# A change to a kernel

A Trainium2 kernel in Tile. Each change is traced through the code before it is run; then its result is given, and at the end why.

## The inputs

From the reference program:

~~~python
D_MODEL = 2048
BATCH = 1
SEQ = 512
DEPTH = 1
CHUNK = 64
PLE_DIM = 256
EPS = 1e-6
A_HEADS = 8
A_HEAD_DIM = 128
A_WIDTH = A_HEADS * A_HEAD_DIM
IDX_HEADS = 16
IDX_DIM = 64
TOPK_MAX = 256
R_HEADS = 8
R_KEY_DIM = 128
R_VAL_DIM = 128
R_WIDTH = R_HEADS * R_VAL_DIM
ROPE_BASE = 10000.0
N_BUCKETS = 32
MAX_DISTANCE = 128
SPLITS = (A_WIDTH, A_WIDTH, A_WIDTH, A_WIDTH,
          IDX_HEADS * IDX_DIM, IDX_DIM, IDX_HEADS,
          R_HEADS * R_KEY_DIM, R_HEADS * R_KEY_DIM,
          R_WIDTH, R_WIDTH,
          D_MODEL, D_MODEL)
IN_WIDTH = int(sum(SPLITS))
SPLIT_POINTS = tuple(int(s) for s in np.cumsum(SPLITS)[:-1])
kernel_name = 'hybrid_dsa_retention_gated_block'
_drawn_inputs = setup_inputs
def setup_inputs(seed: int = 0) -> dict:
    key = jax.random.key(seed)
    ks = jax.random.split(key, 14)
    f32 = jnp.float32
    x = jax.random.normal(ks[0], (BATCH, SEQ, D_MODEL), f32)
    p = jax.random.normal(ks[1], (DEPTH, BATCH, SEQ, PLE_DIM), f32)
    offsets = jax.random.randint(ks[2], (BATCH, 1), 0, 64) * CHUNK
    positions = (offsets + jnp.arange(SEQ)[None, :]).astype(jnp.int32)
    w_in = jax.random.normal(ks[3], (DEPTH, D_MODEL, IN_WIDTH), f32) * D_MODEL ** -0.5
    norm_gain = 1.0 + 0.02 * jax.random.normal(ks[4], (DEPTH, D_MODEL), f32)
    w_a_out = jax.random.normal(ks[5], (DEPTH, A_WIDTH, D_MODEL), f32) * A_WIDTH ** -0.5
    w_b_out = jax.random.normal(ks[6], (DEPTH, R_WIDTH, D_MODEL), f32) * R_WIDTH ** -0.5
    w_o = jax.random.normal(ks[7], (DEPTH, D_MODEL, D_MODEL), f32) * D_MODEL ** -0.5
    ret_gn_gain = 1.0 + 0.02 * jax.random.normal(ks[8], (DEPTH, R_WIDTH), f32)
    w_ple = jax.random.normal(ks[9], (DEPTH, PLE_DIM, D_MODEL), f32) * PLE_DIM ** -0.5
    w_ple_gate = jax.random.normal(ks[10], (DEPTH, D_MODEL, D_MODEL), f32) * D_MODEL ** -0.5
    rel_bias = 0.5 * jax.random.normal(ks[11], (N_BUCKETS, A_HEADS), f32)
    final_gain = 1.0 + 0.02 * jax.random.normal(ks[12], (D_MODEL,), f32)
    return {'x': x, 'p': p, 'positions': positions, 'w_in': w_in, 'norm_gain': norm_gain,
            'w_a_out': w_a_out, 'w_b_out': w_b_out, 'w_o': w_o, 'ret_gn_gain': ret_gn_gain,
            'w_ple': w_ple, 'w_ple_gate': w_ple_gate, 'rel_bias': rel_bias,
            'final_gain': final_gain}
def setup_inputs(seed=0):
    import zlib
    import numpy as np
    out = dict(_drawn_inputs(seed))
    spreads = {}
    factors = {'norm_gain': 4.383, 'ret_gn_gain': 8.0, 'rel_bias': 3.247, 'final_gain': 2.908}
    for name, (base, spread) in spreads.items():
        noise = np.random.default_rng([zlib.crc32(name.encode()), seed]).standard_normal(out[name].shape)
        drawn = base * np.exp(spread * noise) if base else spread * noise
        out[name] = __import__('jax').numpy.asarray(drawn.astype(out[name].dtype))
    for name, factor in factors.items():
        out[name] = (out[name] * factor).astype(out[name].dtype)
    return out
~~~

## The kernel

This version passes the check below. Parts that the changes do not touch are left out, as marked.

~~~python
import collections
import contextlib
import heapq
import math
import concourse.bass as bass
import concourse.tile as tile
from concourse import mybir
from concourse.expressions import RuntimeValue
F32 = mybir.dt.float32
F32R = mybir.dt.float32r
BF = mybir.dt.bfloat16
F16 = mybir.dt.float16
# ... lines 13 to 16 left out
L = 512
# ... lines 18 to 20 left out
NT = L // 128
# ... lines 22 to 33 left out
    fast = False
# ... lines 35 to 39 left out
    fast = True
# ... lines 41 to 53 left out
def block_kernel(tc, flag, cfg, xT, pT, posb, posq, w_in, w_v, w_r0, w_r1, w_ik, w_a, w_b, w_o, w_ple, w_gate,
# ... lines 55 to 57 left out
    fast = cfg.fast
    un_x, un_a, un_m, un_r, un_p = (1.0 / (cfg.w * v) for v in (cfg.x, cfg.a, cfg.m, cfg.r, cfg.p))
    with contextlib.ExitStack() as ctx:
        cp = ctx.enter_context(tc.tile_pool(name="consts", bufs=1))
        up = ctx.enter_context(tc.tile_pool(name="slots", bufs=cfg.u_bufs))
# ... lines 63 to 76 left out
        def P(name):
            return pp.tile([128, L], F32, name=name, tag="p")
# ... lines 79 to 83 left out
        def tok(t):
            return slice(128 * t, 128 * t + 128)
# ... lines 86 to 91 left out
        columns = [0]
        def column(n=1):
            c = slice(columns[0], columns[0] + n)
# ... lines 95 to 115 left out
        state = {"raw": 0, "split": 0, "rate": BG_RATE, "hold": False, "owed": False, "banks": False, "turn": False}
        in_raws, in_big, added = set(), set(), set()
        def raw(src, k0, nk, cols, plus=None):
            raws.append((src, k0, nk, cols, plus))
            return len(raws) - 1
        def block(src, chunks, cols=128):
            ids, k0 = [], 0
            for nk in chunks:
                ids.append(len(units))
                units.append((raw(src, k0, nk, cols), None, nk, cols))
                k0 += nk
            return ids
        def block_pair(s1, s2):
# ... lines 129 to 132 left out
            for r, plus in ((t, b11), (w11, b12), (w21, None), (w22, None), (t, w21), (t, None), (w11, None)):
                units.append((r, plus, 8, 128))
            return list(range(first, first + 7))
        def block_wide_pair(s1, s2):
# ... lines 137 to 142 left out
            for r, plus in ((t, (s1, 0)), (w11, None), (w21, None), (w22, None), (t, (s1, 8)), (t, None), (s, None)):
                units.extend((r[n], plus and (plus[0], plus[1] + k), 2, 512) for n, k in enumerate(ks))
# ... lines 145 to 147 left out
        def add_block(r, b):
            src, k0 = b
            _, _, nk, cols, _ = raws[r]
# ... lines 151 to 201 left out
        todo = collections.deque()
# ... lines 203 to 211 left out
        def step():
# ... lines 213 to 215 left out
            f = todo.popleft() if todo else None
# ... lines 217 to 222 left out
        def drain():
            while todo or soon:
# ... lines 225 to 227 left out
        def gemms(jobs, ahead=None, order=None, each=None, apart=0):
            pss = [P(j[4]) for j in jobs]
# ... lines 230 to 232 left out
            for s in order:
                if s < apart:
# ... lines 235 to 237 left out
                    for term in range(3):
                        for ps, seq, (_, w, parts, c, _) in zip(pss, seqs, jobs):
# ... lines 240 to 245 left out
                for ps, seq, (_, w, parts, c, _) in zip(pss, seqs, jobs):
# ... lines 247 to 259 left out
            return pss
        ALL = slice(0, L)
        def gemm(ids, parts, name, c=ALL, order=None, each=None):
            return gemms([(ids, slice(0, 128), parts, c, name)], order=order, each=each)[0]
        LO, HI = slice(0, 256), slice(256, 512)
        PRODUCTS = ("s3", "a11", "a12", "s4", "s2", "a22", "s1")
        RUNS = [(n, part) for part, ns in enumerate(((0, 1), (0, 1), (2, 3), (2, 3, 4), (4, 5), (5, 6), (6,)))
                for n in ns]
        RUNS = [(n, part % 2) for n, part in RUNS]
        SPLIT_AT = {0: 3, 2: 4, 3: 4, 4: 5, 7: 6, 8: 7, 10: 8, 12: 9}
        LOAD_AT = (0, 2, 4, 6, 8, 10, 12)
        def gemm_pair(ids, X, done, late=False, turned=False):
            p, v, q, r = (P("ps_" + n) for n in ("p", "v", "q", "r"))
# ... lines 273 to 307 left out
            banks = (v, p, q, r, p, v, p)
            runs = [(n, part, range(8)) for n, part in RUNS]
            if late:
                runs[0:4] = [(n, part, ks) for ks in (range(7), (7,)) for n, part, _ in runs[0:4]]
            ended = [0] * 7
            count = 0
            for at, (n, part, ks) in enumerate(runs):
                at = max(at - 4, 0) if late else at
                i, o = ids[n], banks[n]
# ... lines 317 to 320 left out
                if waiting and state["banks"] and 4 <= at <= 9:
# ... lines 322 to 324 left out
                for k in ks:
# ... lines 326 to 328 left out
                    for j, (co, src) in enumerate(moving):
# ... lines 330 to 336 left out
        def combos(lo, hi, name, keep=None, by=1.0, checked=False):
# ... lines 338 to 348 left out
            def sums(k):
# ... lines 350 to 355 left out
            def one(k, i):
# ... lines 357 to 359 left out
                elif i == 1:
                    sums(k)
# ... lines 362 to 400 left out
        u_rv = [block(w, (2,) * 8, n) for w, n in zip((w_r0, w_r1), RV)]
        u_av = block_wide_pair(w_v[0], w_v[1])
        u_r, u_g = [], []
        for h in range(NH):
            u_r.append(block_pair(col(RQ, h), col(RK, h)))
            for n in (2 * h, 2 * h + 1):
                g, m = ((GB, 2 * n), (GA, 2 * n - 16))[n >= 8]
                u_g.append(block_pair(col(g, m), col(g, m + 1)))
# ... lines 409 to 432 left out
        for k in range(KT):
            if k in (1, 2, 3, 4, 5, 7, 9, 11, 13, 15):
                load_to(state["raw"] + 1)
            if k < 10:
                t = U("xk")
                sp.dma_start(t, xT[:, k, :])
                xs.append(t)
# ... lines 440 to 461 left out
        ps_w = P("ps_warm")
# ... lines 463 to 465 left out
        def x_split(k):
# ... lines 467 to 470 left out
            hparts.append((h, l))
        def rstd_nat(name, ts=range(NT)):
            ps = P("ps_ms")
            for t in ts:
                pe.matmul(ps[:, t:t + 1], acc[0][:, tok(t)], ones[:, 0:1], start=True, stop=True)
            r = cp.tile([128, NT], F32, name=name)
            c = slice(ts[0], ts[-1] + 1)
# ... lines 478 to 480 left out
        def bcast(r, name, ts=range(NT)):
            ps = P("ps_bc")
            n = slice(ts[0], ts[-1] + 1)
# ... lines 484 to 486 left out
            for t in ts:
                for i, v in enumerate((rh, rl)):
                    pe.matmul(ps[:, tok(t)], v[:, t:t + 1].to_broadcast([128, 128]), identr, start=(i == 0), stop=(i == 1))
            o = U(name)
            c = slice(128 * ts[0], 128 * ts[-1] + 128)
# ... lines 492 to 503 left out
        for k in range(2, KT):
            todo.append(lambda k=k: x_split(k))
            if k == 2:
                todo.extend([None] * 3)
            else:
                todo.extend([None, None if k % 2 else lambda k=k: rms_acc(xs[k // 2 - 2], k // 2 - 2)] + [None] * (k < 6))
        for k in range(6, KT):
            todo.extend([lambda k=k: rms_acc(xs[k], k), None])
        ps_ikw, *ps_iqs = gemms([(u_ik, slice(0, 128), hparts, ALL, "ps_ikw")]
                                 + [(u_ik, slice(a, a + 128), hparts, slice(128, L), "ps_iq") for a in (128, 256, 384)], 2, apart=1)
        def iq_split(ps):
            if fast:
# ... lines 516 to 519 left out
                for l, h, o, i in ((ta, ta, slice(64, 128), slice(0, 64)), (tz, tz, slice(0, 64), slice(64, 128))):
# ... lines 521 to 530 left out
        R = {}
        kraw = U("kraw")
        act.activation(kraw, ps_ikw, AF.Copy, scale=un_x)
        ix = [iq_split(ps) for ps in ps_iqs[0:2]] + [[]]
        later(12, lambda i=ix[2]: i.extend(iq_split(ps_iqs[2])))
        def f_sum():
            dve.tensor_add(acc[0], acc[0], acc[1])
        def f_rnat():
            R["nat"] = rstd_nat("r_nat")
            acc[0] = acc[1] = None
            r2w = cp.tile([128, NT], F32, name="r2w")
            dve.tensor_mul(r2w, R["nat"], R["nat"])
            dve.tensor_scalar(r2w, r2w, 2.0 ** -5, None, op0=OP.mult)
            R["r2w"] = r2w
            if fast:
                R["natx"] = cp.tile([128, NT], F32, name="natx")
                dve.tensor_scalar(R["natx"], R["nat"], un_x, None, op0=OP.mult)
                rms = column(NT)
                dve.reciprocal(rms, R["nat"])
                dve.tensor_scalar(rms, rms, 64.0, None, op0=OP.mult)
                dve.tensor_scalar(column(NT), R["nat"], 4.0, None, op0=OP.mult)
                dve.tensor_copy(column(KT), ng)
                dve.tensor_scalar(gn, gn, cfg.a, None, op0=OP.mult)
            else:
                R["natx"] = R["nat"]
        wq = cp.tile([128, NT, 16], F32, name="wq")
        def f_keys1():
            ps = P("ps_kn")
            for t in range(NT):
                pe.transpose(ps[:, tok(t)], kraw[:, tok(t)], ident)
# ... lines 561 to 563 left out
            for t in range(NT):
                c = slice(128 * t, 128 * t + 64)
                dve.tensor_scalar(kn[:, c], ps[:, c], R["nat"][:, t:t + 1], None, op0=OP.mult)
                dve.tensor_scalar(wq[:, t, :], ps[:, 128 * t + 64:128 * t + 80], R["r2w"][:, t:t + 1], None,
# ... lines 568 to 570 left out
            R["pkn"] = ps
# ... lines 572 to 574 left out
            R["k"] = kn, kmv, krs
        def f_keys2():
            kn, kmv, krs = R["k"]
            kd = U("kd")
            for t in range(NT):
                c = slice(128 * t, 128 * t + 64)
# ... lines 581 to 583 left out
            R["kd"] = kd
        def f_values():
            v = U("rvx")
            for t in range(NT):
                act.activation(v[:, 48 * t:48 * t + 48], R["pkn"][:, 128 * t + 80:128 * t + 128], AF.Copy,
                               scale=R["nat"][:, t:t + 1])
# ... lines 590 to 595 left out
        def f_keys3():
            ps = P("ps_kT")
            for t in range(NT):
                pe.transpose(ps[:, tok(t)], R["kd"][:, tok(t)], ident)
            if fast:
                ikh, ikl = pair(U("ik"))
                act.activation(ikh, ps, AF.Copy, scale=INDEX_K)
                low_part(ikl, ps, ikh, INDEX_K, True)
            else:
                ikh = U("ikh", F32R)
                ikl = U("ikl", F32R)
                act.activation(ikh, ps, AF.Copy)
                dve.tensor_sub(ikl, ps, ikh.bitcast(F32))
            R["ik"] = ikh, ikl
        relf = U("relf")
        thr = cp.tile([128, 128], F32, name="thr")
        d2 = cp.tile([128, 2, 32], F16, name="d2")
        d_back = cp.tile([128, 1], F32, name="d_back")
        def f_bcast():
            R["b"] = bcast(R["nat"], "r_b")[0]
        def f_pos():
            rel_i = U("rel_i", I32)
            pool.tensor_tensor(rel_i, pos_i, pos_i[:, 0:1].to_broadcast([128, L]), op=OP.subtract)
            dve.tensor_copy(relf, rel_i)
            pool.tensor_tensor(posq_i, posq_i, pos_i[:, 0:1].to_broadcast([128, 128]), op=OP.subtract)
            dve.tensor_copy(thr, posq_i)
            dve.tensor_scalar(thr, thr, tb[:, 64:65], -1.0, op0=OP.add, op1=OP.mult)
            dl = R["dl"] = cp.tile([128, 32], F32, name="dl")
            dve.scalar_tensor_tensor(dl, tb[:, 32:64], tb[:, 65:66], tb[:, 0:32], op0=OP.mult, op1=OP.add)
            da = U("da")[:, 0:32]
            dve.scalar_tensor_tensor(da, dl, -1.0, dl, op0=OP.mult, op1=OP.max)
            d8 = R["d8"] = S("d8", 8)
            dve.max(d8, da)
        def f_table1():
            R["pd"] = P("ps_d")
            pe.matmul(R["pd"][:, 0:128], R["d8"][:, 0:1].to_broadcast([128, 128]), ident, start=True, stop=True)
        def f_table2():
            d8, dl = R["d8"], R["dl"]
            dve.max(d8, R["pd"][:, 0:128])
            e = cp.tile([128, 1], F32, name="d_exp")
            dve.tensor_scalar(e.bitcast(I32), d8[:, 0:1].bitcast(I32), 0x7F800000, None, op0=OP.bitwise_and)
            dve.tensor_scalar(e, e, 2.0 ** -100, None, op0=OP.max)
            up_to = cp.tile([128, 1], F32, name="d_up")
            dve.tensor_scalar(up_to.bitcast(I32), e.bitcast(I32), -1.0, 268.0 * 2 ** 23, op0=OP.mult, op1=OP.add)
            dve.tensor_scalar(d_back.bitcast(I32), e.bitcast(I32), 1.0, (-5.0 if fast else -15.0) * 2 ** 23, op0=OP.mult, op1=OP.add)
            if fast:
                dve.tensor_copy(column(), e)
            dve.tensor_scalar(dl, dl, up_to, None, op0=OP.mult)
            dve.tensor_copy(d2[:, 0, :], dl)
            dve.tensor_sub(dl, dl, d2[:, 0, :])
            dve.tensor_copy(d2[:, 1, :], dl)
        def f_rope1():
            ang = U("ang")
            dve.tensor_copy(ang, pos_i)
            dve.tensor_scalar(ang, ang, invf, None, op0=OP.mult)
            kk = U("kk")
            dve.tensor_scalar(kk, ang, TWO_PI_INV, ROUND, op0=OP.mult, op1=OP.add)
            dve.tensor_scalar(kk, kk, ROUND, None, op0=OP.subtract)
            R["ang"], R["kk"] = ang, kk
        def f_turns(i):
            ang = R["ang"]
            for c in (PI_A, PI_B, PI_C, PI_D)[2 * i:2 * i + 2]:
                dve.scalar_tensor_tensor(ang, R["kk"], -c, ang, op0=OP.mult, op1=OP.add)
            if i:
                dve.tensor_scalar(ang, ang, PI_CLAMP, -PI_CLAMP, op0=OP.min, op1=OP.max)
        def f_rope2():
            ang = R["ang"]
            st = U("st")
            act.activation(st, ang, AF.Sin)
            dve.scalar_tensor_tensor(ang, ang, -1.0, ang, op0=OP.mult, op1=OP.max)
            ct = U("ct")
            act.activation(ct, ang, AF.Sin, scale=-1.0, bias=halfpi)
            dve.tensor_scalar(st[0:64, :], st[0:64, :], -un_x, None, op0=OP.mult)
            if fast:
                dve.tensor_scalar(st[64:128, :], st[64:128, :], un_x, None, op0=OP.mult)
                dve.tensor_scalar(ct, ct, un_x, None, op0=OP.mult)
            R["ct"], R["st"] = ct, st
        rd = dp.tile([2, NT, 128, L], F32, name="rd")
        act.activation(identr, ident, AF.Copy)
        N3 = [None] * 3
        todo.extend(N3 * 2 + [f_sum] + N3 * 3 + [f_rnat] + N3 * 3 + [f_bcast, None, f_keys1] + N3 * 3 + [f_keys2] + N3 * 2 + [f_keys3] + N3 + [f_values] + N3)
        later(80, f_pos)
        later(88, f_table1)
        later(92, f_table2)
        later(96, f_rope1)
# ... lines 681 to 693 stand in the diff
                R["isc"] = B("isc")
            a = R["isc"][:, IOFF[t]:IOFF[t] + ln]
            if n == 0:
# ... lines 697 to 705 stand in the diff
        x_away = [(n, k) for k in range(cfg.x_away) for n in PRODUCTS[4:]]
        hd = dp.tile([len(x_away), 128, L], F32, name="hd") if x_away else None
        x_at = {nk: hd[i] for i, nk in enumerate(x_away)}
        xn = {}
        def xn_load(k):
            for i in (k, k + 8):
                xn[i] = U("xn")
                sp.dma_start(xn[i], xT[:, i, :])
        def xn_norm(k):
            for i in (k, k + 8):
                dve.scalar_tensor_tensor(xn[i], xn[i], ng[:, i:i + 1], R["b"], op0=OP.mult, op1=OP.mult)
        Xh, h_step = combos(lambda k: xn[k], lambda k: xn[k + 8], "h", lambda n, k: x_at.get((n, k)))
        def x_steps(k):
            load = [lambda: xn_load(k + 1)] if k < 7 else []
            return load + [lambda: xn_norm(k)] + [lambda i=i: h_step(k, i) for i in range(X_STEPS)]
        for m in range(3):
            index_tile(m, ix[m])
        for m in range(3, 8):
            ix = iq_split(gemm(u_iq[m], hparts, "ps_iq", slice(128, L)))
            index_tile(m, ix)
        mneg = cp.tile([128, 1280], BF, name="mneg")
        def f_masks():
            for t in range(1, NT):
                o = IOFF[t] + 128 * t + 64
                dve.memset(R["isc"][0:64, o:o + 64], -3.2e38)
            dve.memset(mneg[:, 0:128], 0.0)
            dve.memset(mneg[0:64, 64:128], NEG)
        todo.append(f_masks)
        state["rate"] = BG_RATES[0]
        def topk_round(t, last):
            a = R["isc"][:, IOFF[t]:IOFF[t] + 128 * (t + 1)]
            m8 = S("m8", 8)
            dve.max(m8, a)
            dve.match_replace(out=a, in_to_replace=m8, in_values=a, imm_value=-3.39e38)
            if last:
                dve.tensor_scalar(mneg[:, TOFF[t]:TOFF[t] + 128 * (t + 1)], a, -3.3e38, NEG,
                                  op0=OP.is_gt, op1=OP.mult)
        scr = dp.tile([NH, 128, 1280], F32, name="scr")
        bias_e = {}
        def bias_mask(b, i, big):
            t, gs = b
            ln = 128 * (t + 1)
            per = 1024 // ln
            if i == 0:
                if big:
                    t2 = bp.tile([128, 2560], F16, name="mk", tag="b")
                    bias_e[b] = [t2[:, 0:1024], t2[:, 1024:2048]]
                else:
                    bias_e[b] = []
            if i % per == 0 and not big:
                bias_e[b].append(up.tile([128, 1024], F16, name="mk2", tag="u"))
            q = 4 * gs[i // 4] + i % 4
            act.activation(bias_e[b][i // per][:, ln * (i % per):ln * (i % per + 1)], relf[:, :ln], AF.Sign,
                           bias=thr[:, q:q + 1])
        def bias_mm(b):
            t, gs = b
            ln = 128 * (t + 1)
            mk = bias_e.pop(b)
            per = 1024 // ln
            ps = P("ps_bias")
            for n in range(len(gs)):
                for i in range(2):
                    for j in range(4):
                        m = 4 * n + j
                        pe.matmul(ps[32 * j:32 * j + 32, ln * n:ln * n + ln], d2[:, i, :], mk[m // per][:, ln * (m % per):ln * (m % per + 1)],
                                  start=(i == 0), stop=(i == 1), tile_position=(0, 32 * j))
            return ps
        def bias_out(b, ps):
            t, gs = b
            ln = 128 * (t + 1)
            e = U("bev")
            act.activation(e[:, :ln * len(gs)], ps[:, :ln * len(gs)], AF.Copy, scale=d_back)
            for n, g in enumerate(gs):
                dst = bass.AP(tensor=scr.tensor, offset=scr.offset + 16 * (g % 8) * 1280 + TOFF[t],
                              ap=[[1280, 16], [128 * 1280, NH], [1, ln]])
                later(14 + 4 * n, lambda dst=dst, n=n: pool.dma_start(out=dst, in_=e[:, ln * n:ln * n + ln]))
        def bias_banks(banks):
            for b, ps in [(b, bias_mm(b)) for b in banks]:
                bias_out(b, ps)
        def topk_halves(r, t):
            a = R["isc"][:, IOFF[t]:IOFF[t] + 128 * (t + 1)]
            m8 = []
            def largest():
                m8.append(S("m8", 8))
# ... lines 790 to 798 left out
        for r in range(16):
            for t in range(1, NT):
                f = lambda r=r, t=t: topk_round(t, r == 15)
                halves[f] = topk_halves(r, t)
                rounds.append(f)
        bg.append(lambda: xn_load(0))
        for k in range(8):
            bg.extend(x_steps(k))
        bg.extend([lambda: None] * 3)
        bg.extend(rounds)
        n_behind = [-len(bg)]
        if not fast:
            bg.append(lambda: state.update(rate=BG_RATES[3]))
        banks = [(t, tuple(range(8 * t + g, 8 * t + g + n))) for t, n in reversed(tuple(enumerate((4, 2, 1, 1))))
                 for g in range(0, 8, n)]
        for n in range(0, len(banks), 4):
            run = banks[n:n + 4]
            bg.extend([lambda b=b, i=i, j=j: bias_mask(b, i, j > 1 and not fast) for j, b in enumerate(run)
                       for i in range(4 * len(b[1]))])
            bg.append(lambda run=run: waiting.append(run))
# ... lines 819 to 835 left out
        def values(ids, n, each=lambda s: None):
            pss = [P("ps_vn") for _ in range(NT)]
            seq = ksteps(ids)
            for s, (i, k) in enumerate(seq):
# ... lines 840 to 844 left out
                for t in range(NT):
                    o = pss[t][:, 0:n]
                    pe.matmul(o, a[:, tok(t)], h[:, k], start=(s == 0), stop=False)
                    pe.matmul(o, a[:, tok(t)], l[:, k], start=False, stop=False)
                    pe.matmul(o, b[:, tok(t)], h[:, k], start=False, stop=(s == KT - 1))
                    step()
                each(s)
            return pss
        def normal(ps, t, n):
            v = U("rv")
            act.activation(v[:, 0:n], ps[:, 0:n], AF.Copy, scale=R["natx"][:, t:t + 1])
# ... lines 856 to 858 left out
        def retention(h):
            hc = slice(128 * (h % 4), 128 * (h % 4) + 128)
# ... lines 861 to 865 left out
            ct, st = R["ct"], R["st"]
# ... lines 867 to 886 left out
            def scores():
                ps = E["ps"] = P("ps_rs")
                for t in range(NT):
                    pe.matmul(ps[:, tok(t)], E[1][:, tok(t)], E[0][:, tok(t)], start=True, stop=True)
            def decay():
                at = E["at"] = U("at")
                dve.tensor_mul(at.rearrange("p (t q) -> p t q", t=NT), E["ps"].rearrange("p (t q) -> p t q", t=NT),
                               dect[:, None, 0:128].to_broadcast([128, NT, 128]))
            def keys(i):
                if i == 0:
                    ps = E["pk"] = P("ps_t")
                    for t in range(3):
                        pe.transpose(ps[:, tok(t)], E[1][:, tok(t)], ident)
# ... lines 900 to 902 left out
            def states(i):
                if i == 0:
                    ps = E["ps"] = P("ps_kv")
                    for t in range(3):
                        pe.matmul(ps[:, tok(t)], E["kn"][:, tok(t)], rv[:, tok(t)], start=True, stop=True)
# ... lines 908 to 910 left out
                else:
                    for t in (1, 2):
                        dve.scalar_tensor_tensor(E["s"][:, tok(t)], E["s"][:, tok(t - 1)], g128, E["ps"][:, tok(t)],
                                                 op0=OP.mult, op1=OP.add)
            def values_out(t):
                if t == 0:
                    E["py"] = P("ps_y")
                    E["st"] = S("gst", 24)
                    E["mv"] = S("gmv", 8)
                o = E["py"][:, tok(t)]
                pe.matmul(o, E["at"][:, tok(t)], rv[:, tok(t)], start=True, stop=(t == 0))
                if t:
                    pe.matmul(o, E["qt"][:, tok(t - 1)], E["s"][:, tok(t - 1)], start=False, stop=True)
            def norm():
                st, mv, py = E["st"], E["mv"], E["py"]
                for t in range(NT):
                    dve.bn_stats(st[:, 6 * t:6 * t + 6], py[:, tok(t)])
# ... lines 928 to 933 left out
            def scale():
                mv, rs = E["mv"], E["rs"]
                yn = U("yn")
                for t in range(NT):
                    dve.tensor_scalar(yn[:, tok(t)], E["py"][:, tok(t)], mv[:, 2 * t:2 * t + 1], rs[:, t:t + 1],
# ... lines 939 to 950 left out
            steps += [(n, lambda i=i: states(i)) for i, n in enumerate((42, 44, 46))]
# ... lines 952 to 961 left out
        for i in range(2):
# ... lines 963 to 967 left out
            for t, ps in enumerate(values(u_rv[i], RV[i], each)):
# ... lines 969 to 997 left out
        def values_pair(ids):
            banks = {}
            E = {}
            def copy(n, b):
                E[n] = [U(n) for _ in range(2)]
                for j in range(2):
                    act.activation(E[n][j], banks[b][j], AF.Copy)
            def out(f, b, n, i, half, at=(0, 0), *rest):
                for j in range(2):
                    later(at[j], lambda j=j: value_out(i, 2 * half + j, f, banks[b][j], E[n][j], *(rest or ((2, 3, 10),))))
            def last():
                copy("e3", "p")
                for f, b, n, half, at in ((dve.tensor_sub, "p", "pv", 1, (2, 6)), (dve.tensor_add, "r", "e3", 0, (10, 16))):
                    for j in range(2):
                        low = LAST_LOWS[2 * half + j] - at[j]
                        later(at[j], lambda f=f, b=b, n=n, half=half, j=j, low=low: value_out(
                            1, 2 * half + j, f, banks[b][j], E[n][j], (6, low, low + 13) if fast else (6, 9, 22), True))
# ... lines 1015 to 1022 left out
            for n, b in enumerate("vpqrpvp"):
                if b not in banks:
                    banks[b] = [P("ps_v" + b) for _ in range(2)]
                seq = ksteps(ids[n])
                for s, (i, k) in enumerate(seq):
# ... lines 1028 to 1033 left out
                    for j in range(2):
                        a, c = x[:, tok(j)], x[:, tok(2 + j)]
                        o = banks[b][j]
# ... lines 1037 to 1051 left out
        def gate_pair(ids, finish):
            if state["banks"]:
# ... lines 1054 to 1070 left out
        if fast:
            while len(bg) > n_behind[0]:
                late_rounds.extend(halves[bg.popleft()])
# ... lines 1074 to 1089 left out
        state["banks"] = True
        for n, u in enumerate(u_rz):
# ... lines 1092 to 1118 left out
        def attention_head(h):
            hc = slice(128 * (h % 4), 128 * (h % 4) + 128)
            E = {}
            mx = S("mx", 4)
            sums = S("sums", 4)
# ... lines 1124 to 1133 left out
            def values_load(i):
                if h % 4 == 0:
# ... lines 1136 to 1138 left out
                    av.append(t)
                    sp.dma_start(t.bitcast(F32) if i < 6 and not fast else t, vd[h // 4, i])
                if fast and i == NT - 1:
                    E["v"] = tuple(zip(*(pair(t) for t in av)))
# ... lines 1143 to 1146 left out
            def logits(t):
                ln = 128 * (t + 1)
                ps = P("ps_l")
                if t or fast:
                    three(ps[:, :ln], E["aqs"], E["aks"], tok(t), slice(0, ln))
                else:
                    pe.matmul(ps[:, :ln], E["aq"][:, tok(t)], E["ak"][:, 0:ln], start=True, stop=True)
                lg = E["bm"][:, TOFF[t]:TOFF[t] + ln]
                dve.tensor_tensor_reduce(out=lg, in0=ps[:, :ln], in1=lg, scale=1.0, scalar=-3e38,
                                         op0=OP.add, op1=OP.max, accum_out=mx[:, t:t + 1])
            def exps():
# ... lines 1158 to 1160 left out
                for t in range(NT):
                    lg = E["bm"][:, TOFF[t]:TOFF[t] + 128 * (t + 1)]
                    act.activation(lg, lg, AF.Exp, bias=nm[:, t:t + 1], scale=by, accum_out=sums[:, t:t + 1])
            def normalize():
                ri = S("ri", 4)
                dve.reciprocal(ri, sums)
# ... lines 1167 to 1169 left out
            def turn(i):
                ps = E["pt", i] = P("ps_pt")
                js = [(0, t) for t in range(4)] if i == 0 else [(1, 1), (1, 2), (1, 3), (3, 3)] if i == 1 \
                    else [(2, 2), (2, 3)]
                for n, (j, t) in enumerate(js):
                    pe.transpose(ps[:, tok(n)], E["bm"][:, TOFF[t] + 128 * j:TOFF[t] + 128 * j + 128], ident)
# ... lines 1176 to 1191 left out
            def low(i):
                n = (512, 384, 256)[i]
                c = slice(JOFF[i], JOFF[i] + n)
# ... lines 1195 to 1203 left out
            def outs(n):
                if n == 0:
                    E["po"] = P("ps_o")
# ... lines 1207 to 1219 left out
            def gate(i):
# ... lines 1221 to 1225 left out
                else:
                    aparts.append(split(E["z"], "a", gain=cfg.a))
            steps = [(-18, loads)] + [(-5, lambda: parts("aq")), (-4, lambda: parts("ak"))] * (not fast) + [(1, mask)]
            steps += [(2 * i, lambda i=i: values_load(i)) for i in range(NT if fast else 7)]
            steps += [(n, lambda t=t: logits(t)) for t, n in enumerate((6, 7, 8, 9))]
            steps += [(10, exps), (13, normalize), (15, lambda: gate(0))]
            steps += [(19, lambda i=i: turn(i)) for i in range(3)]
            steps += [(n, lambda i=i: high(i)) for i, n in enumerate((20, 20, 21))]
            steps += [(n, lambda i=i: low(i)) for i, n in enumerate((21, 21, 22))]
            steps += [(n, lambda i=i: outs(i)) for i, n in enumerate((25, 25, 27, 27))]
# ... lines 1236 to 1238 left out
        def b_load(h):
            t = U("bk")
            sp.dma_start(t, bd[h])
            later(25, lambda: bparts.append(split(t, "b", 1, gn[:, h:h + 1])))
        for n in range(NH // 2):
            if n == NH // 2 - 1:
                while bg or waiting:
                    bg.popleft()() if bg else bias_banks(waiting.popleft())
                todo.extend([late_round] * len(late_rounds))
# ... lines 1248 to 1253 left out
        def gate_load(m):
            if m < 16:
                gates.append(U("sg"))
# ... lines 1257 to 1272 left out
        for m in PAIRED:
# ... lines 1274 to 1281 left out
            if m >= 8:
                todo.extend([lambda k=m - 8, i=i: x_step(k, i) for i in (1, 0, 2, 3)])
# ... lines 1284 to 1288 left out
        for m in range(8):
# ... lines 1290 to 1303 left out
            if m == 7:
                todo.extend([None] * 24)
                for k in range(2):
                    t = U("pk")
                    sp.dma_start(t, pT[:, k, :])
                    todo.append(lambda t=t: pparts.append(split(t, "p", 1, gain=cfg.p)))
                todo.extend([None] * 20)
            gemm_pair(u_d[m], Xm, done, late=(m == 0))
        R_ORDER = [k + 8 * i for i in range(2) for k in range(7)] + [7, 15]
        todo.extend([lambda k=k: r_split(k) for k in R_ORDER])
# ... lines 1314 to 1316 left out
        for n, k in enumerate(SUM_ORDER):
            for i, at in ((0, 0), (2, 2), (3, 5)):
                later(18 + 8 * n + at, lambda k=k, i=i: r_sums(k, i))
        for m in range(MF):
# ... lines 1321 to 1325 left out
            ps = P("ps_pw")
# ... lines 1327 to 1337 left out
        A, C3 = slice(0, 384), slice(384, 512)
        ypair = {}
        BOTH = slice(0, 2 * L)
# ... lines 1341 to 1352 left out
        def finish_pair(n, s):
# ... lines 1354 to 1369 left out
            def sums():
# ... lines 1371 to 1376 left out
            for i, f in zip(at, (mul, own, add, squares, lambda: gains(0), lambda: gains(1), sums)):
# ... lines 1378 to 1401 left out
        for n, u in enumerate(u_ep):
# ... lines 1403 to 1423 left out
        def b_rms():
            ps = P("ps_mb")
            pe.matmul(ps[:, 0:1], acc[0][:, C3], ones[:, 0:1], start=True, stop=True)
            dve.tensor_scalar(r3[:, 2:3], ps[:, 0:1], 1.0 / D, EPS, op0=OP.mult, op1=OP.add)
        def turn_r():
            ps = P("ps_rn")
            for j in range(4):
                pe.transpose(ps[:, tok(j)], (rt if fast else ys)[MF + j][:, C3], ident)
            act.activation(rn, ps, AF.Copy)
        N2 = [None] * 2
        todo.extend(N2 + [lambda k=k: p_load(k) for k in range(2)])
        for m in range(6):
            todo.extend([lambda m=m: y_load(m)] + N2)
        todo.extend([None] * 6 + [b_sum])
        for m in (6, 8, 10):
            todo.extend(N2 + [lambda m=m: y_load(m)])
        todo.extend([lambda j=j: residual(MF + j) for j in range(4)])
        todo.extend([None] * 4 + [b_rms, None, None, turn_r])
        def wide(ids, parts, pss, ms, natural):
            seq = ksteps(ids)
            for s, (i, k) in enumerate(seq):
# ... lines 1445 to 1451 left out
                for ps, j in zip(pss, ms):
# ... lines 1453 to 1456 left out
                    else:
                        pe.matmul(ps[:, A], h[:, k, tok(j)], a, start=first, stop=False)
                        pe.matmul(ps[:, A], h[:, k, tok(j)], b, start=False, stop=False)
                        pe.matmul(ps[:, A], l[:, k, tok(j)], a, start=False, stop=last)
# ... lines 1461 to 1481 left out
        def judge2():
            F["pe"] = [P("ps_e") for _ in range(2)]
            for ps, c in zip(F["pe"], (slice(0, L), slice(L, STATS))):
# ... lines 1485 to 1494 left out
        pgs = [P("ps_pg") for _ in range(4)]
# ... lines 1496 to 1498 left out
        sg = [U("sg") for _ in range(4)]
        for j in range(4):
            act.activation(sg[j][:, A], pgs[j][:, A], AF.Sigmoid, scale=un_r)
        def sq_add(j):
            dve.tensor_add(acc[0][:, A], acc[0][:, A], sg[j][:, A])
        for j in range(4):
            pw = P("ps_pw")
            wide(u_t[1], pparts, [pw], [j], False)
            y = ys[MF + j]
            mul_scaled(sg[j][:, A], pw[:, A], sg[j][:, A], un_p)
            (pool if j == 1 else dve).tensor_add(y[:, A], (rt[MF + j] if fast else y)[:, A], sg[j][:, A])
            act.activation(sg[j][:, A], y[:, A], AF.Square)
            if j == 1:
                sq_add(0)
            if j == 2 and fast:
                judge2()
        for j in range(1, 4):
            sq_add(j)
        for j in range(4):
            y = ys[MF + j]
            act.activation(y[:, A], y[:, A], AF.Copy, scale=fg[:, MF + j:MF + j + 1])
        if fast:
            registers = nc.alloc_registers("flag")
            later(15, lambda: load_flag(ET.DVE, ET.Activation, ET.Pool, ET.SP))
        todo.extend([None] * 6 + [a_rms, judge3 if fast else None, None, a_bc])
        todo.extend([lambda m=m: (a_out(m), a_out(m + 1)) for m in range(0, 16, 2)])
        pg, pw = P("ps_tg"), [P("ps_tw") for _ in range(2)]
        wide(u_t[0], rparts, [pg], [0], True)
        s = U("sg")
        act.activation(s, pg, AF.Sigmoid, scale=un_r)
        act.activation(wact[:, 0:1], ones[:, 0:1], AF.Sqrt)
        seq = ksteps(u_t[1])
        split_to(len(units))
        for c, o in zip((LO, HI), pw):
            for n, (i, k) in enumerate(seq):
                h, l = loaded[i]
                a, b = pparts[n][0][:, C3], pparts[n][1][:, C3]
                pe.matmul(o[:, LO], a, h[:, k, c], start=(n == 0), stop=False)
                pe.matmul(o[:, LO], a, l[:, k, c], start=False, stop=False)
                pe.matmul(o[:, LO], b, h[:, k, c], start=False, stop=(n == 1))
                step()
        drain()
        pns = [P("ps_yn") for _ in range(MF // 4)]
        for m in range(MF):
            pe.transpose(pns[m // 4][:, tok(m % 4)], ys[m][:, C3], ident)
        if fast:
            load_flag(ET.PE)
        sq = U("sq")
        for i, c in enumerate((LO, HI)):
            mul_scaled(s[:, c], pw[i][:, LO], s[:, c], un_p)
            dve.tensor_add(s[:, c], s[:, c], rn[:, c])
            act.activation(sq[:, c], s[:, c], AF.Square, accum_out=r3[:, i:i + 1])
        e = r3[:, 2:3]
        dve.scalar_tensor_tensor(e, r3[:, 0:1], 1.0 / D, e, op0=OP.mult, op1=OP.add)
        rms, rl = cp.tile([128, 1], F32, name="rms"), cp.tile([128, 1], F32, name="rl")
        act.activation(rms, r3[:, 1:2], AF.Sqrt, scale=1.0 / D, bias=e)
        sf = U("sf")
        dve.tensor_mul(sf, s, fgn)
        dve.reciprocal(rl, rms)
        for c in (LO, HI):
            act.activation(sf[:, c], sf[:, c], AF.Copy, scale=rl)
        sp.dma_start(out_b[:, MF * 128:], sf)
        for q in range(MF // 4):
            o = U("yo")
            if q == 1:
                act.activation(o, pns[q], AF.Copy, scale=rl)
            else:
                dve.tensor_scalar(o, pns[q], rl, None, op0=OP.mult)
            (sp, act, act)[q].dma_start(out_b[:, L * q:L * q + L], o)
        if fast:
            return RuntimeValue.of_register_unchecked(registers, min_val=0, max_val=1)
RV = 480, 496
MF = 12
ME = 4
DONE_AT = (1, 2, 3, 6, 7, 8, 9), (3, 5, 8, 25, 31, 34, 36), (3, 5, 8, 18, 20, 21, 23)
SUM_ORDER = (0, 1, 2, 3, 5, 6, 7, 4)
IN_RAWS = 2
AHEAD = 3
LOADS = 5
BG_RATE = 4
BG_RATES = (2, 5, 40, 7, 6)
ADD_LAG = 24
X_BACK = (4, 6, 8, 10, 12, 14, 22, 24, 26, 28, 30, 32)
# ... lines 1582 to 1587 stand in the diff
ROUNDS_AT = 19, 44
ROUNDS_IN_HEAD = 15, 44, 106, 106
QK_LOW = 5, 9
THR = [None, -90, -63, -45, -31, -22, -15, -11, -7, -6, -5, -4, -3, -2, -1, 0,
       1, 2, 3, 4, 5, 6, 7, 8, 12, 16, 23, 32, 46, 64, 91]
ROW = [15, 14, 13, 12, 11, 10, 9, 8, 7, 6, 5, 4, 3, 2, 1, 0,
       17, 18, 19, 20, 21, 22, 23, 24, 25, 26, 27, 28, 29, 30, 31]
def _layout(x, p, positions, w_in, norm_gain, w_a_out, w_b_out, w_o, ret_gn_gain,
            w_ple, w_ple_gate, rel_bias, final_gain):
    import numpy as np
    f32 = np.float32
    def tiles(w, c=128):
        k, n = w.shape
        return np.ascontiguousarray(w.reshape(k // 128, 128, n // c, c).transpose(2, 1, 0, 3))
    def chans(v):
        return v.reshape(-1, 128).T
    w = np.asarray(w_in)[0]
    o = {}
    o["xT"] = np.ascontiguousarray(np.asarray(x)[0].T.reshape(KT, 128, L).transpose(1, 0, 2))
    o["pT"] = np.ascontiguousarray(np.asarray(p)[0, 0].T.reshape(2, 128, L).transpose(1, 0, 2))
    pos = np.asarray(positions)[0]
    o["posb"] = np.ascontiguousarray(np.broadcast_to(pos[None, :], (128, L)))
    o["posq"] = np.ascontiguousarray(np.repeat(pos.reshape(128, 4).T, 32, axis=0))
    o["w_in"] = np.concatenate([tiles(w[:, a:b]) for a, b in
                                ((0, 2048), (3072, 5120), (5200, 7248), (8272, 13392))])
    o["w_v"] = tiles(w[:, 2048:3072], 512)
    rv = w[:, 7248:8272].reshape(D, 2, 512)
    for i in range(2):
        o[f"w_r{i}"] = tiles(rv[:, i, :RV[i]], RV[i])[0]
    o["w_ik"] = np.ascontiguousarray(
        np.concatenate([w[:, 5120:5200], rv[:, 0, RV[0]:], rv[:, 1, RV[1]:], w[:, 4096:4480]],
                       axis=1).reshape(KT, 128, 512).transpose(1, 0, 2))
    o["w_a"] = tiles(np.asarray(w_a_out)[0])
    o["w_b"] = tiles(np.asarray(w_b_out)[0])
    o["w_o"] = tiles(np.asarray(w_o)[0])
    o["w_ple"] = np.ascontiguousarray(
        np.asarray(w_ple)[0].reshape(2, 128, 16, 128).transpose(1, 2, 0, 3).reshape(128, 32, 128))
    o["w_gate"] = tiles(np.asarray(w_ple_gate)[0])
    o["w_gt"] = tiles(np.asarray(w_ple_gate)[0][:, 1536:], 512)
    o["w_pt"] = tiles(np.asarray(w_ple)[0][:, 1536:], 512)
    o["fgb"] = np.ascontiguousarray(np.broadcast_to(np.asarray(final_gain)[None, 1536:], (128, 512)))
    tab = np.asarray(rel_bias)
    t = np.zeros((128, 66), f32)
    for q in range(4):
        for b in range(31):
            t[32 * q + b, 8 * q:8 * q + 8] = tab[ROW[b]]
            t[32 * q + b, 32 + 8 * q:40 + 8 * q] = tab[ROW[b - 1]]
        t[32 * q:32 * q + 32, 64] = [-1e9] + [i - 0.5 for i in THR[1:]] + [1e9]
        t[32 * q:32 * q + 32, 65] = [1.0] + [-1.0] * 31
    o["tab"] = t
    o["gains"] = np.ascontiguousarray(np.concatenate(
        [chans(np.asarray(norm_gain)[0]), chans(np.asarray(final_gain)), chans(np.asarray(ret_gn_gain)[0])], axis=1))
    c = np.zeros((128, 130), f32)
    c[:, :128] = np.eye(128)
    c[:, 128] = np.tile((10000.0 ** (-np.arange(64) / 64.0)).astype(f32), 2)
    c[:, 129] = math.pi / 2
    o["cst"] = c
    s = np.arange(128)[:, None]
    q = np.arange(128)[None, :]
    dec = np.zeros((128, NH, 257))
    for h in range(NH):
        g = math.log(1.0 - 2.0 ** (-5.0 - h))
        dec[:, h, :128] = np.where(q // 64 >= s // 64, np.exp(g * np.abs(q - s)), 0.0) * 128.0 ** -0.5
        dec[:, h, 128:256] = np.exp(g * (q + 1.0))
        dec[:, h, 256] = np.exp(g * (127.0 - s[:, 0])) * 128.0 ** -0.5
    o["dec"] = dec.astype(f32)
    return o
OUTS = {"y": (128, MF, 384), "ya": (128, 16 - MF, 384), "yb": (128, D)}
def _assemble(y, ya, yb):
    import numpy as np
    def rows(t):
        return t.transpose(2, 1, 0).reshape(t.shape[2], -1)
    return np.concatenate([np.concatenate([rows(y), rows(ya)], axis=1), yb])[None]
def kernel(**inputs):
    import numpy as np
    import concourse.bacc as bacc
    from concourse.bass_utils import run_bass_kernel_spmd
    arrays = _layout(**inputs)
    nc = bacc.Bacc("TRN2", target_bir_lowering=False, num_devices=1, dynamic_dma_scratch_size=1024)
    args = [nc.dram_tensor(n, a.shape, mybir.dt.from_np(a.dtype), kind="ExternalInput").ap()
            for n, a in arrays.items()]
    for n, shape in OUTS.items():
        args.append(nc.dram_tensor(n, shape, F32, kind="ExternalOutput").ap())
# ... lines 1671 to 1678 left out
~~~

## The check

Each version is built for the chip and then run in the instruction-level simulator with its race detector on. The run must end, and the outputs must be finite and agree with the reference within bounds. A version can fail by a data race, a semaphore race, a deadlock, NaN or inf, wrong values, a read of memory that it has not written, or a refusal by the build. The simulator fills memory that was never written with NaN and refuses most reads of bytes that still belong to an earlier tile. Tile gives a tile its slot at its first write; tiles of one tag take their slots in the order in which the code first writes them, while other ready work may be reordered; a deadlock over slots is found when the kernel is built.

## Change 1, to the kernel above

~~~diff
--- before.py
+++ after.py
@@ -681,13 +681,14 @@
         later(104, lambda: f_turns(0))
         later(112, lambda: f_turns(1))
         later(120, f_rope2)
-        def index_score(n, lhsT, t):
+        def index_mm(ps, n, lhsT, t):
             ikh, ikl = R["ik"]
             ln = 128 * (t + 1)
-            ps = P("ps_is")
             q = lhsT[:, tok(t)]
             pe.matmul(ps[:, :ln], q, ikh[:, :ln], start=True, stop=False)
             pe.matmul(ps[:, :ln], q, ikl[:, :ln], start=False, stop=True)
+        def index_sum(ps, n, t):
+            ln = 128 * (t + 1)
             rl = U("relu")
             act.activation(rl[:, :ln], ps[:, :ln], AF.Relu)
             if n == 0 and t == 1:
@@ -697,9 +698,33 @@
                 dve.tensor_scalar(a, rl[:, :ln], wq[:, t, n:n + 1], None, op0=OP.mult)
             else:
                 dve.scalar_tensor_tensor(a, rl[:, :ln], wq[:, t, n:n + 1], a, op0=OP.mult, op1=OP.add)
+        def index_score(n, lhsT, t):
+            ps = P("ps_is")
+            index_mm(ps, n, lhsT, t)
+            index_sum(ps, n, t)
+        def index_rows(banks, m, ix, ts):
+            ikh, ikl = R["ik"]
+            for t in ts:
+                ln = 128 * (t + 1)
+                pss = banks[t] = [P("ps_is") for _ in range(2)]
+                for i, (rows, k) in enumerate(((0, ikh), (1, ikh), (0, ikl))):
+                    for s in range(2):
+                        r = slice(64, 128) if rows != s else slice(0, 64)
+                        pe.matmul(pss[s][:, :ln], ix[s][r, tok(t)], k[r, :ln], start=(i == 0), stop=(i == 2))
         def index_tile(m, ix):
             if m > 1:
-                todo.extend(N3)
+                todo.extend(N3[fast:])
+            if fast:
+                banks = {}
+                runs = BATCHES[m]
+                rows = [lambda ts=ts: index_rows(banks, m, ix, ts) for ts in runs]
+                todo.append(rows[0])
+                for n, ts in enumerate(runs):
+                    sums = [lambda s=s, t=t: index_sum(banks[t][s], 2 * m + s, t) for t in ts for s in range(2)]
+                    if n + 1 < len(runs):
+                        sums[-1] = lambda f=sums[-1], g=rows[n + 1]: (f(), g())
+                    todo.extend(sums)
+                return
             for s in range(2):
                 for t in range(1, NT):
                     todo.append(lambda s=s, t=t: index_score(2 * m + s, ix[s], t))
@@ -1582,6 +1607,7 @@
 HEAD = 13
 WARM = 11
 MANUAL = True
+BATCHES = [((1, 2, 3),)] * 7 + [((1,), (2, 3))]
 LAST_LOWS = 44, 100, 15, 22
 QUERIES = 18
 ROTATE_AT = (0, 3, 5, 7), (8, 9, 11, 13)
~~~

### Trace

1. Hunks in order.
 - Hunk 1: `index_score` is split into `index_mm` (PE, two 128-row products into `ps`) and `index_sum` (ACT Relu, DVE accumulation into `R["isc"]`).
 - Hunk 2: `index_score` is rebuilt from the two. New `index_rows` takes two `"p"` tiles per `t` and issues six 64-row matmuls. `index_tile` gets a fast branch over `BATCHES[m]`, and its padding becomes `N3[fast:]`.
 - Hunk 3: the constant `BATCHES`, eight entries.

2. Old form, for reference. `index_mm` opens with `q, ikh`, `start=True, stop=False` and closes with `q, ikl`, `start=False, stop=True`. The non-fast path has the same instructions in the same order. In `index_mm` the argument `n` is unused, and `index_sum` computes its own `ln`. No name is missing.

3. Do the indices of `BATCHES` hold? `[((1, 2, 3),)] * 7` gives entries 0 to 6, each with the single run `(1, 2, 3)`. Entry 7 is `((1,), (2, 3))`. `index_tile` is called for m = 0, 1, 2 and then 3 to 7, so all eight lookups exist. Every m covers t = 1, 2, 3 once, and s = 0, 1 gives n = 2m and 2m+1, from 0 to 15, which fits `wq[..., 16]`.

4. Which rows does `index_rows` take?
 - s=0: `(0, ikh)` gives `r = slice(0, 64)`, `(1, ikh)` gives 64:128, `(0, ikl)` gives 0:64.
 - s=1: `(0, ikh)` gives 64:128, `(1, ikh)` gives 0:64, `(0, ikl)` gives 64:128.
 - The fast `iq_split` loops over `(ta, ta, slice(64, 128), slice(0, 64))` and `(tz, tz, slice(0, 64), slice(64, 128))` as `l, h, o, i`. That reads as low part into `o`, high part in `i`: `ta` has high at 0:64 and low at 64:128, and `tz` is the reverse. Its body is partly left out.
 - With that layout each s gets qh·kh, ql·kh and qh·kl. The operands `ix[s][r, ...]` and `k[r, ...]` start on the same partition, 0 or 64.

5. Do both halves of `ikh` and `ikl` hold keys? The old 128-row product of high and low query rows with `ikh` only makes sense if the 64 key rows appear twice, and `kd` is transposed over all 128 columns. The old code read all 128 rows of both, so the new row slices read nothing that was not read before.

6. Numerics: the old sum also had ql·kl. It is now dropped. For a pair of 16-bit parts this is a product of two low parts, far below qh·kh; for fp16 parts it is about 2^-22 relative. It could move a top-k choice only at a near tie. No printed line makes this larger than the fp32 rounding of a reordered sum.

7. Accumulation bits: each `pss[s]` is its own tile, so its own bank. The first write has `start=(i == 0)` and the last has `stop=(i == 2)`. M is 128 (`tok(t)`), so all four quadrants are covered by the opening matmul. ln is 256, 384 or 512 fp32, at most 2 KiB. Two open groups are in different banks, so neither clears the other's bits.

8. Row tiles into one bank: rows 0:64 and 64:128 are different row tiles, and the Trainium skill's PSUM page says that two TensorE writes from different row tiles into one bank may collide, and queue order alone does not forbid it. Order for t=1, banks A and B:
 - M0: low rows, A
 - M1: high rows, B
 - M2: high rows, A
 - M3: low rows, B
 - M4: low rows, A
 - M5: high rows, B

 Can M0 and M2 be live together? M2 needs the high row group, which M1 occupies. M1 starts no earlier than M0 and streams the same ln columns. The skill's TensorE page says that matmuls start and end in program order. So M2 streams only after M1, which ends after M0. M3 (low, B) against M1 (high, B): M3 starts no earlier than M2, which follows M1. M4 (low, A) against M2 (high, A): M4 needs the low group from M3, which started after M2 with the same length. M5 against M3 is alike. Concurrent pairs are M0/M1, M2/M3 and M4/M5, always A with B. The alternation keeps the same-bank writes apart, though by a narrow margin, and no semaphore does so. A detector that demands an explicit order between any two row tiles of a bank would report it. This stays the main open risk.

9. Between t values: t=2 opens new tiles in other banks. A foreground matmul with all 128 rows needs both row groups, so it begins after both halves.

10. The first write of the score tile: `if n == 0 and t == 1: R["isc"] = B("isc")`. In m=0 the sums run t outer and s inner, so the first is s=0, t=1, n=0. n=1 follows on the same slice and accumulates onto written data. For t=2 and t=3 the n=0 sum also comes first. No slice is accumulated before it is written.

11. Closures: `rows` captures `banks`, `m` and `ix` of one `index_tile` call, and `ts` is bound by default. `sums` binds s and t, and reads `banks[t][s]` only when run. For m=7: `rows[0]`, the sum (1,0), then the last sum fused with `rows[1]`, which fills `banks[2]` and `banks[3]`, then four sums. `ix[2]` is filled by `later(12, ...)` before use, as the same list object is passed. `R["ik"]` is read lazily, after `f_keys3` in the queue.

12. PSUM slots. A run `(1, 2, 3)` needs 2 × 3 = 6 banks before its sums are emitted. A foreground `gemm` for `u_iq` holds one open bank, making 7. `f_table1` may hold an eighth, `R["pd"]`, which its DVE read frees without PE. Each row pair closes before the next opens, and its Relu needs nothing later on PE. Earlier sums are all emitted before the next `rows[0]`.

 In the section after m=7, `values` opens four banks `ps_vn`. m=7 takes 2 banks, then 4. The second run's first pair may wait for an ACT Relu already emitted. 4 + 4 = 8 banks.

13. Could a six-bank run spill under the four open banks? Queue length per tile: before, 6 (m≤1) or 9; now 7 or 2+7 = 9. The growth is two entries in total, from m = 0 and 1. How many entries one `gemm` pops is in lines left out, so tile 6's exact place is not visible.

14. Operand rules: ACT reads PSUM and writes SBUF, DVE reads SBUF, and the matmul inputs are SBUF with start partitions 0 and 64, both permitted tile starts. SBUF growth is nil, with the same `"relu"` tiles.

15. Weighing. Indices, row halves, flags and first writes hold. Open points are the same-bank row tiles (step 8), which lean on in-order starts and alternating banks, and the bank count at the `values` boundary (step 13). The riskiest new access is M2 into `pss[0]` after M0; the inner `for s in range(2)` keeps them apart. The forecast is a pass, with a reported bank conflict as the most likely failure, then a slot deadlock.

Verdict before the run: it passes the check (chance of passing: 62 in 100).

### Result

The version failed with a data race.

~~~text
PsumBankConflict: PSUM bank conflict (core 0): PE WRITE(ps_is_870) and the earlier PE WRITE(ps_is_870) both use PSUM bank 4, partitions 0-31, and nothing orders them: the earlier instruction is PE instruction #764 and engine PE is only synchronized with PE instructions through #714. PSUM collision: two Tensor Engine matmuls from different row tiles (stationary operands at SBUF partitions 0 and 64, tiling mode 64x128) write the same PSUM bank quadrant (partitions 0-127 and 0-127) without ordering. The PE array runs different row tiles of one tiling mode concurrently; on trn2 this is NRT error 1004 (PSUM_COLLISION) at 4 or more fp32 columns per matmul and silently wrong sums at 1-2 columns.
Prior Instruction I-872 :  PE Matmult wait:S[Activation_49]>=64 out=[dt.float32@ps_is_870_set:[[512, 128], [1, 256]]] in=[dt.float16@ik_826_set:[[1024, 64], [1, 256]], dt.float16@taz_529_set+128:[[1024, 64], [1, 128]]] start_tensor_calc=True stop_tensor_calc=False tile_size=(64, 128) tile_position=(0, 0) ldweights=False 
Current Instruction I-874 :  PE Matmult out=[dt.float32@ps_is_870_set:[[512, 128], [1, 256]]] in=[dt.float16@ik_826_set+65536:[[1024, 64], [1, 256]], dt.float16@taz_529_set+65664:[[1024, 64], [1, 128]]] start_tensor_calc=False stop_tensor_calc=False tile_size=(64, 128) tile_position=(64, 0) ldweights=False 
~~~

## Trying a fix

Step 8 found it: I-872 is its M0 and I-874 its M2, both into `ps_is_870`, bank 4, from row tiles 0 and 64 of mode 64x128. A repair must leave each bank one 64-row tile, so `ikh` takes one 128-row product and only `ikl` stays split.

~~~diff
--- before.py
+++ after.py
@@ -708,8 +708,9 @@
                 ln = 128 * (t + 1)
                 pss = banks[t] = [P("ps_is") for _ in range(2)]
-                for i, (rows, k) in enumerate(((0, ikh), (1, ikh), (0, ikl))):
-                    for s in range(2):
-                        r = slice(64, 128) if rows != s else slice(0, 64)
-                        pe.matmul(pss[s][:, :ln], ix[s][r, tok(t)], k[r, :ln], start=(i == 0), stop=(i == 2))
+                for s in range(2):
+                    pe.matmul(pss[s][:, :ln], ix[s][:, tok(t)], ikh[:, :ln], start=True, stop=False)
+                for s in range(2):
+                    r = slice(64 * s, 64 * s + 64)
+                    pe.matmul(pss[s][:, :ln], ix[s][r, tok(t)], ikl[r, :ln], start=False, stop=True)
         def index_tile(m, ix):
             if m > 1:
~~~

Each bank now gets one 128-row write and one 64-row write, so no bank sees two row tiles of one mode. The sum is still qh·kh + ql·kh + qh·kl, and the two `ikl` products stay in opposite halves and different banks. The risks are that the detector also wants order between a 128-row and a 64-row write, and the unchanged count of six banks per run. Neither looks likely. Chance of passing: 82 in 100.

The patched version passed the check.

The pass confirms that one 128-row write followed by one 64-row write per bank is accepted, and that the six-bank runs cause no slot deadlock; the patched version was not run on a chip. It cures the fault: each `ikh` product is again one 128-row matmul, as before the change, and only the `ikl` products use 64 rows. "A repair must" overstates: ordering the writes would also do. "six banks per run" is false for entry 7, with two and four. The kept sum rests on the partly left-out `iq_split`.

## Why change 1 failed

The deciding rule is in the Trainium skill's PSUM page: different row tiles may not write one bank at the same time, and software must synchronise them. Before the change, `lhsT[:, tok(t)]` used all 128 rows for both products, so no score bank was written from a 64-row tile.

A chip may be harmed: for concurrent writes of this kind that page measured error 1004 at 4 or more columns, and these matmuls have 256 to 512. This exact alternation was not run on a chip.

The trace in hindsight. Step 8 found the right pair, cited the right rule, and noted that a detector wanting explicit order "would report it". It then went wrong with "The alternation keeps the same-bank writes apart". That took program-order starts and ends, plus one intervening matmul in the high row group, for ordering. The TensorE page's statements about program order concern when matmuls start and finish; the PSUM page leaves the ordering of row tiles in one bank to software.

Step 15 repeats the mistake by saying that the inner `for s in range(2)` "keeps them apart". The counts in steps 3 and 13 hold on recount. The slot deadlock that steps 12 and 13 left open did not appear: the patched version keeps `BATCHES` as it was, six-bank runs included, and passed.

To carry over. When a matmul is cut into row tiles, list the row tile of every write to each PSUM bank and quadrant; if one bank and quadrant gets different row tiles of one tiling mode with only PE queue order or an interleaved matmul between them, treat it as a conflict.
